# A change to a kernel

A Trainium2 kernel in Tile. Each change is traced through the code before it is run; then its result is given, and at the end why.

## The inputs

From the reference program:

~~~python
D_MODEL = 2048
BATCH = 1
SEQ = 256
DEPTH = 2
CHUNK = 64
Q_BLOCK = 128
D_MIX = D_MODEL
D_POOL = D_MIX // 2
D_DIFF = D_MIX - D_POOL
POOL_WINDOWS = (2, 4, 8, 16)
N_POOL_GROUPS = len(POOL_WINDOWS)
POOL_GROUP_DIM = D_POOL // N_POOL_GROUPS
DIFF_HEADS = 8
DIFF_V_DIM = D_DIFF // DIFF_HEADS
DIFF_QK_DIM = DIFF_V_DIM // 2
D_QK = DIFF_HEADS * 2 * DIFF_QK_DIM
D_IN = 2 * D_POOL + 2 * D_QK + 2 * D_DIFF
ROPE_THETA = 10000.0
EPS = 1e-6
NEG_INF = -1e30
kernel_name = "hybrid_pool_diffattn_sandwich_adaln"
_drawn_inputs = setup_inputs
def setup_inputs(seed: int = 0) -> dict:
    key = jax.random.key(seed)
    ks = jax.random.split(key, 20)
    f32 = jnp.float32
    nrm = lambda k, shape, s: jax.random.normal(k, shape, f32) * s
    x = jax.random.normal(ks[0], (BATCH, SEQ, D_MODEL), f32)
    c = jax.random.normal(ks[1], (BATCH, D_MODEL), f32)
    offset = jax.random.randint(ks[2], (BATCH, 1), 0, 8192, dtype=jnp.int32)
    positions = offset + jnp.arange(SEQ, dtype=jnp.int32)[None, :]
    return {
        "x": x,
        "c": c,
        "positions": positions,
        "w_ada": nrm(ks[3], (DEPTH, D_MODEL, 3 * D_MODEL), 0.1 * D_MODEL ** -0.5),
        "b_ada": nrm(ks[4], (DEPTH, 3 * D_MODEL), 0.01),
        "g_pre": 1.0 + nrm(ks[5], (DEPTH, D_MODEL), 0.02),
        "w_in": nrm(ks[6], (DEPTH, D_MODEL, D_IN), D_MODEL ** -0.5),
        "w_pool": nrm(ks[7], (DEPTH, N_POOL_GROUPS, POOL_GROUP_DIM, POOL_GROUP_DIM), POOL_GROUP_DIM ** -0.5),
        "pool_scale": 1.0 + nrm(ks[8], (DEPTH, D_POOL), 0.02),
        "lambda_q1": nrm(ks[9], (DEPTH, DIFF_QK_DIM), 0.1),
        "lambda_k1": nrm(ks[10], (DEPTH, DIFF_QK_DIM), 0.1),
        "lambda_q2": nrm(ks[11], (DEPTH, DIFF_QK_DIM), 0.1),
        "lambda_k2": nrm(ks[12], (DEPTH, DIFF_QK_DIM), 0.1),
        "subln_g": 1.0 + nrm(ks[13], (DEPTH, DIFF_V_DIM), 0.02),
        "w_out": nrm(ks[14], (DEPTH, D_MIX, D_MODEL), D_MIX ** -0.5),
        "g_post": 1.0 + nrm(ks[15], (DEPTH, D_MODEL), 0.02),
    }
def setup_inputs(seed=0):
    import zlib
    import numpy as np
    out = dict(_drawn_inputs(seed))
    spreads = {}
    factors = {'pool_scale': 3.661, 'lambda_q1': 3.883, 'subln_g': 3.893, 'g_post': 2.684}
    for name, (base, spread) in spreads.items():
        noise = np.random.default_rng([zlib.crc32(name.encode()), seed]).standard_normal(out[name].shape)
        drawn = base * np.exp(spread * noise) if base else spread * noise
        out[name] = __import__('jax').numpy.asarray(drawn.astype(out[name].dtype))
    for name, factor in factors.items():
        out[name] = (out[name] * factor).astype(out[name].dtype)
    return out
~~~

## The kernel

This version passes the check below. Parts that the changes do not touch are left out, as marked.

~~~python
import math
from contextlib import ExitStack
import numpy as np
import concourse.bass as bass
import concourse.tile as tile
from concourse import mybir
from concourse._compat import with_exitstack
F32 = mybir.dt.float32
F32R = mybir.dt.float32r
BF16 = mybir.dt.bfloat16
I32 = mybir.dt.int32
AF = mybir.ActivationFunctionType
ALU = mybir.AluOpType
AX = mybir.AxisListType
PSUM = bass.MemoryType.PSUM
DEPTH = 2
S = 256
D = 2048
P = 128
NST = S // P
KT = D // P
NB = 512
H = 8
DQK = 64
HALF = 32
# ... lines 26 to 29 left out
SCALE = 1.0 / math.sqrt(DQK)
LAM_INIT = [0.8 - 0.6 * math.exp(-0.3 * i) for i in range(DEPTH)]
INV_FREQ = (
    1.0, 0.7498942, 0.56234133, 0.4216965, 0.31622776, 0.23713736, 0.17782794, 0.13335215,
    0.1, 0.07498942, 0.056234129, 0.042169649, 0.031622775, 0.023713738, 0.017782794, 0.013335215,
    0.01, 0.0074989423, 0.0056234132, 0.0042169648, 0.0031622779, 0.0023713738, 0.0017782794, 0.0013335215,
    0.001, 0.00074989418, 0.00056234130, 0.00042169649, 0.00031622778, 0.00023713738, 0.00017782794, 0.00013335215,
)
U, GP, Q, K, V, GD = (0, 1), (2, 3), (4, 5), (6, 7), (8, 9), (10, 11)
def _pi_parts():
    hi, lo = 2 * math.pi, 2.4492935982947064e-16
    parts, rem = [], hi
    for _ in range(5):
        q = 2.0 ** (math.floor(math.log2(rem)) - 7)
        p = math.floor(rem / q) * q
        parts.append(p)
# ... lines 46 to 51 stand in the diff
        pool = lambda name, bufs, **kw: ctx.enter_context(tc.tile_pool(name=name, bufs=bufs, **kw))
        self.cp = pool("cp", 1)
        self.sp = pool("sp", 2)
        self.zp = pool("zp", 12)
        self.hp = pool("hp", 9)
        self.rawp = pool("rawp", 4)
        self.wp = pool("wp", 3)
        self.adap = pool("adap", 3)
        self.tp = pool("tp", 4)
        self.pp = pool("pp", 2)
# ... lines 62 to 73 stand in the diff
        self.pos_i = self.t(cp, [P, NST], "posi", I32)
        nc.sync.dma_start(self.pos_i, a["positions"])
        c_row = [self.t(self.adap, [1, D // 2], "ada") for _ in range(2)]
        for i in range(2):
            nc.sync.dma_start(c_row[i], a["c"][:, i * D // 2 : (i + 1) * D // 2])
        self.cols = self.t(cp, [P, DEPTH, 80], "cols")
        nc.sync.dma_start(self.cols, a["cols"])
        self.invf = self.t(cp, [P, HALF], "invf")
# ... lines 82 to 90 stand in the diff
        nc.vector.memset(self.halfpi, math.pi / 2)
        self.ind = self.t(cp, [1, P], "ind", BF16)
        nc.vector.memset(self.ind, 0.0)
        nc.vector.memset(self.ind[:, 0:CHUNK], 1.0)
        self.neg = self.t(cp, [1, CHUNK], "neg", BF16)
        nc.vector.memset(self.neg, NEG)
        self.sqj = self.t(cp, [P, NB], "sqj", BF16)
        self.cb = self.t(cp, [P, D], "cb")
        for j in range(4):
# ... lines 100 to 116 stand in the diff
        for l in range(DEPTH):
            for j in range(2):
                nc.vector.tensor_tensor(prod[:, 2 * l + j, :], lam[:, l, 2 * j, :], lam[:, l, 2 * j + 1, :], op=ALU.mult)
        dots = self.t(self.sp, [P, 2 * DEPTH], "lamdots")
        nc.vector.tensor_reduce(dots, prod, axis=AX.X, op=ALU.add)
        ex = self.t(self.sp, [P, DEPTH, 2], "lamexp")
        nc.scalar.activation(ex.rearrange("p l j -> p (l j)"), dots, AF.Exp)
        for l in range(DEPTH):
            nc.vector.scalar_tensor_tensor(
                self.nlam[:, l : l + 1], ex[:, l, 1:2], LAM_INIT[l], ex[:, l, 0:1], op0=ALU.subtract, op1=ALU.subtract
            )
    def rope_tables(self):
        nc, cp = self.nc, self.cp
        v = nc.vector
        W = NST * HALF
        ft, it = self.t(self.tp, [P, 5, W], "t2"), self.t(self.tp, [P, 2, W], "t2", I32)
        pos = self.t(cp, [P, NST], "posf")
# ... lines 134 to 136 left out
        for st in range(NST):
            v.tensor_scalar(ang[:, st * HALF : (st + 1) * HALF], self.invf, pos[:, st : st + 1], None, op0=ALU.mult)
        parts, last = _pi_parts()
        inv = 1.0 / (2 * math.pi)
        sh = 8192.0
        v.tensor_scalar(ni, ang, inv, None, op0=ALU.mult)
        v.tensor_copy(nf, ni)
        v.tensor_scalar(hi_i, nf, 1.0 / sh, None, op0=ALU.mult)
        v.tensor_copy(nh, hi_i)
        v.scalar_tensor_tensor(nl, nh, -sh, nf, op0=ALU.mult, op1=ALU.add)
        terms = [(41000.0 * sh * p, nh, sh * p) for p in parts] + [(sh / 2 * p, nl, p) for p in parts]
        terms.sort(key=lambda z: -z[0])
        for _, n, c in terms:
            v.scalar_tensor_tensor(ang, n, -c, ang, op0=ALU.mult, op1=ALU.add)
        v.tensor_scalar(ni, ang, inv, None, op0=ALU.mult)
        v.tensor_copy(nf, ni)
        for c in last:
            v.scalar_tensor_tensor(ang, nf, -c, ang, op0=ALU.mult, op1=ALU.add)
        v.scalar_tensor_tensor(mag, ang, -1.0, ang, op0=ALU.mult, op1=ALU.max)
        self.cos = [self.t(cp, [P, NST, HALF], f"cos{i}") for i in range(2)]
        self.sin = [self.t(cp, [P, NST, 2, HALF], f"sin{i}") for i in range(2)]
        cos, sin = self.cos[1], self.sin[1]
        nc.scalar.activation(cos.rearrange("p s d -> p (s d)"), mag, AF.Sin, bias=self.halfpi, scale=-1.0)
        a3 = ang.rearrange("p (s d) -> p s d", s=NST)
        nc.scalar.activation(sin[:, :, 1, :], a3, AF.Sin)
        v.tensor_scalar(sin[:, :, 0, :], sin[:, :, 1, :], -1.0, None, op0=ALU.mult)
        v.tensor_scalar(self.cos[0], cos, SCALE, None, op0=ALU.mult)
        v.tensor_scalar(self.sin[0], sin, SCALE, None, op0=ALU.mult)
    def rsqrt(self, ss, n, mul, tag):
        v = self.nc.vector
        x = self.t(self.sp, [P, n], tag + "x")
        yi = self.t(self.sp, [P, n], tag + "y", I32)
        self.rsqrt_start(x, yi, ss, mul, v)
        y = yi.bitcast(F32)
        h = self.t(self.sp, [P, n], tag + "h")
        for _ in range(3):
            v.scalar_tensor_tensor(h, y, -0.5, y, op0=ALU.mult, op1=ALU.mult)
            v.tensor_tensor(h, h, x, op=ALU.mult)
            v.scalar_tensor_tensor(y, h, 1.5, y, op0=ALU.add, op1=ALU.mult)
        return y
    def rsqrt_start(self, x, yi, ss, mul, eng):
        v = self.nc.vector
        eng.tensor_scalar(x, ss, mul, EPS, op0=ALU.mult, op1=ALU.add)
        v.tensor_scalar(yi, x.bitcast(I32), 1, None, op0=ALU.logical_shift_right)
        v.tensor_scalar(yi, yi, -1, 0x5F3759DF, op0=ALU.mult, op1=ALU.add)
    def split(self, src, shape, hi_tag, lo_tag, pool):
        nc = self.nc
        hi = self.t(pool, shape, hi_tag, F32R)
        lo = self.t(pool, shape, lo_tag, F32R)
# ... lines 186 to 200 stand in the diff
        sc = slice(16 + kt, 17 + kt)
        v.scalar_tensor_tensor(self.A[l][:, sl], m[:, 0, sc], m[:, 1, sc], self.b1[:, l, sl], op0=ALU.add, op1=ALU.add)
        v.tensor_tensor(self.A[l][:, sl], self.A[l][:, sl], self.cols[:, l, 48 + kt : 49 + kt], op=ALU.mult)
        v.scalar_tensor_tensor(self.B[l][:, sl], m[:, 0, sl], m[:, 1, sl], self.cols[:, l, sl], op0=ALU.add, op1=ALU.add)
    def gate(self, l):
        nc = self.nc
        col = self.t(self.sp, [P, KT], "gcol")
# ... lines 208 to 242 stand in the diff
                nc.tensor.matmul(
# ... lines 244 to 380 stand in the diff
        self.subln = self.t(self.cp, [P, P], "subln")
    def load_pool_weights(self, l):
# ... lines 383 to 389 stand in the diff
        for ct in range(2):
# ... lines 391 to 419 stand in the diff
            t1 = self.t(self.tp, [P, 8, 2, HALF], "rt", bufs=3)
            t2 = self.t(self.tp, [P, 8, 2, HALF], "rt", bufs=3)
            cosb = cos[:, st, :].unsqueeze(1).to_broadcast([P, 16, HALF])
            v.tensor_tensor(t1.rearrange("p g e d -> p (g e) d"), zz.rearrange("p g e d -> p (g e) d"), cosb, op=ALU.mult)
            for e in range(2):
# ... lines 425 to 482 stand in the diff
                self.sqj[:, i * P : (i + 1) * P], av[:, i * P : (i + 1) * P], AF.Square, scale=rs[:, 2 * i : 2 * i + 1],
                accum_out=ss[:, i : i + 1],
            )
        x, y, w, f = sm("arx", 4), sm("ary", 4, I32), sm("arw", 4), sm("af", 4)
        self.rsqrt_start(x, y, ss, 1.0 / P, gp)
        yf = y.bitcast(F32)
        for _ in range(3):
            gp.tensor_tensor(w, yf, yf, op=ALU.mult)
            gp.tensor_tensor(w, w, x, op=ALU.mult)
# ... lines 492 to 517 stand in the diff
            o = b[:, ct * S : (ct + 1) * S]
            bd = self.band[:, g, :]
# ... lines 520 to 528 stand in the diff
                nc.tensor.matmul(
# ... lines 530 to 592 stand in the diff
    band = np.zeros((4, S, S), np.float32)
    for g, w in enumerate(WINDOWS):
        d = s[None, :] - s[:, None]
        cnt = np.minimum(s + 1, w).astype(np.float32)
        band[g] = np.where((d >= 0) & (d < w), np.float32(1) / cnt[None, :], np.float32(0)) - np.eye(S, dtype=np.float32)
    blocks = np.concatenate([band[:, :P, :P], band[:, P:, P:], band[:, :P, P : P + 16]], axis=2)
    return {
        "invf": np.broadcast_to(np.array(INV_FREQ, np.float32), (P, HALF)),
        "ident": np.eye(P, dtype=np.float32),
        "band": blocks.transpose(1, 0, 2),
    }
def kernel(**inputs):
    import concourse.bacc as bacc
    from concourse.bass_utils import run_bass_kernel_spmd
    i = {k: np.asarray(v) for k, v in inputs.items()}
    cols = lambda v: v.reshape(DEPTH, -1, P).transpose(2, 0, 1)
    host = {
        "x": i["x"].reshape(S, D),
        "c": i["c"].reshape(1, D),
        "positions": i["positions"].reshape(NST, P).T,
        "cols": np.concatenate([cols(i["b_ada"]), cols(i["g_pre"]), cols(i["g_post"])], axis=2),
        "lam": np.stack([i[k] for k in ("lambda_q1", "lambda_k1", "lambda_q2", "lambda_k2")], axis=1).reshape(1, -1),
        "subln_g": i["subln_g"],
        "pool_scale": i["pool_scale"],
        "w_ada": i["w_ada"].transpose(0, 2, 1).reshape(DEPTH, 48, P, D),
        "w_in": i["w_in"].reshape(DEPTH, KT, P, 12, NB).transpose(0, 3, 2, 1, 4),
        "w_out": i["w_out"].reshape(DEPTH, KT, P, 4, NB).transpose(0, 3, 2, 1, 4),
        "w_pool": i["w_pool"].reshape(DEPTH, 4, 2, P, S).transpose(0, 3, 1, 2, 4).reshape(DEPTH, P, 8, S),
# ... lines 621 to 628 left out
    out = nc.dram_tensor("out_0", (S, D), F32, kind="ExternalOutput").ap()
# ... lines 630 to 632 left out
    return np.asarray(r.results[0]["out_0"]).reshape(1, S, D)
~~~

## The check

Each version is built for the chip and then run in the instruction-level simulator with its race detector on. The run must end, and the outputs must be finite and agree with the reference within bounds. A version can fail by a data race, a semaphore race, a deadlock, NaN or inf, wrong values, a read of memory that it has not written, or a refusal by the build. The simulator fills memory that was never written with NaN and refuses most reads of bytes that still belong to an earlier tile. Tile gives a tile its slot at its first write; tiles of one tag take their slots in the order in which the code first writes them, while other ready work may be reordered; a deadlock over slots is found when the kernel is built. The race detector takes semaphore waits and drains, with what follows from them, as order. Queue order serves between TensorE's matmuls and transposes, except in the row-tile case below; on another engine it does not order a compute instruction's write after an earlier compute instruction's read, whatever the distance. It also counts as data races, when nothing orders them, two engines on one PSUM bank and 32-partition quadrant, reads included; two matmuls from different row tiles of one tiling mode into one bank and quadrant; and two Pool instructions in which different Q7 cores both read or both write the same 16 partitions, the cores being counted from each operand's start partition. A wait on an engine's compute instruction covers its earlier compute instructions. Most reads of SBUF or PSUM bytes last written under another tensor's name are refused, padding included.

## Change 1, to the kernel above

~~~diff
--- before.py
+++ after.py
@@ -46,6 +46,11 @@
         rem -= p
     last = parts[:2] + [(hi - parts[0] - parts[1]) + lo]
     return parts, last
+class Unit:
+    def __init__(self, w, l, nb, k, first, last, more):
+        self.w, self.l, self.nb, self.k = w, l, nb, k
+        self.first, self.last, self.more = first, last, more
+        self.extras = []
 class Kern:
     def __init__(self, ctx, tc, a, out):
         self.tc, self.nc, self.a, self.out = tc, tc.nc, a, out
@@ -62,12 +67,14 @@
         self.accp = pool("accp", 4, space=PSUM)
         self.psp = pool("psp", 4, space=PSUM)
         self.n = 0
+        self.live = 0
     def name(self, s):
         self.n += 1
         return f"{s}{self.n}"
     def t(self, pool, shape, tag, dt=F32, **kw):
         return pool.tile(shape, dt, tag=tag, name=self.name(tag), **kw)
     def ps(self):
+        self.live += 1
         return self.t(self.psp, [P, 512], "ps")
     def setup(self):
         nc, a, cp = self.nc, self.a, self.cp
@@ -82,9 +89,6 @@
         nc.sync.dma_start(self.invf, a["invf"])
         self.ident = self.t(cp, [P, P], "ident")
         nc.sync.dma_start(self.ident, a["ident"])
-        self.x = [self.t(cp, [P, D], f"x{st}") for st in range(NST)]
-        for st in range(NST):
-            nc.sync.dma_start(self.x[st], a["x"][st * P : (st + 1) * P, :])
         self.ones = self.t(cp, [P, P], "ones")
         nc.vector.memset(self.ones, 1.0)
         self.halfpi = self.t(cp, [P, 1], "halfpi")
@@ -100,17 +104,22 @@
             b = self.ps()
             nc.tensor.matmul(b, self.ones[0:1, :], c_row[j // 2][0:1, (j % 2) * 512 : (j % 2 + 1) * 512], start=True, stop=True)
             nc.scalar.copy(self.cb[:, j * 512 : (j + 1) * 512], b)
-        self.rope_tables()
+        self.live -= 4
         self.b1 = self.t(cp, [P, DEPTH, 32], "b1")
         nc.vector.tensor_scalar(self.b1, self.cols[:, :, 16:48], 1.0, None, op0=ALU.add)
         self.mod = [self.t(cp, [P, 2, 48], f"mod{l}") for l in range(DEPTH)]
         self.A = [self.t(cp, [P, KT], f"A{l}") for l in range(DEPTH)]
         self.B = [self.t(cp, [P, KT], f"B{l}") for l in range(DEPTH)]
+    def load_x(self):
+        self.x = [self.t(self.cp, [P, D], f"x{st}") for st in range(NST)]
+        for st in range(NST):
+            self.nc.sync.dma_start(self.x[st], self.a["x"][st * P : (st + 1) * P, :])
     def late_setup(self):
         nc, a, cp = self.nc, self.a, self.cp
+        self.rope_tables()
         self.band = self.t(cp, [P, 4, 272], "band")
         nc.sync.dma_start(self.band, a["band"])
-        lam = self.t(self.adap, [P, DEPTH, 4, DQK], "ada")
+        lam = self.t(self.zp, [P, DEPTH, 4, DQK], "z")
         nc.sync.dma_start(lam.rearrange("p l v d -> p (l v d)"), a["lam"].partition_broadcast(P))
         self.nlam = self.t(cp, [P, DEPTH], "nlam")
         prod = self.t(self.tp, [P, 2 * DEPTH, DQK], "t2")
@@ -186,15 +195,28 @@
         nc.scalar.copy(hi, src)
         nc.vector.tensor_tensor(lo, src, hi.bitcast(F32), op=ALU.subtract)
         return hi, lo
-    def ada(self, l, nt):
-        nc = self.nc
-        for i in range(2):
-            c = slice(i * D // 2, (i + 1) * D // 2)
-            w = self.t(self.adap, [P, D // 2], "ada")
-            nc.sync.dma_start(w, self.a["w_ada"][l, nt][:, c])
-            nc.vector.scalar_tensor_tensor(
-                w, w, 1.0, self.cb[:, c], op0=ALU.mult, op1=ALU.mult, accum_out=self.mod[l][:, i, nt : nt + 1]
-            )
+    def ada_load(self, lead=False):
+        if self.to_load:
+            l, nt, i = self.to_load.pop(0)
+            w = self.t(self.zp, [P, D // 2], "z") if lead else self.t(self.adap, [P, D // 2], "ada")
+            self.nc.sync.dma_start(w, self.a["w_ada"][l, nt][:, i * D // 2 : (i + 1) * D // 2])
+            self.loaded.append(w)
+    def ada(self, l, nt, i, load=True):
+        w = self.loaded.pop(0)
+        self.nc.vector.scalar_tensor_tensor(
+            w, w, 1.0, self.cb[:, i * D // 2 : (i + 1) * D // 2], op0=ALU.mult, op1=ALU.mult,
+            accum_out=self.mod[l][:, i, nt : nt + 1],
+        )
+        if load:
+            self.ada_load()
+        if i and 16 <= nt < 32:
+            self.ab(l, nt - 16)
+            if nt % 2:
+                self.ready[l].append((nt - 16) // 2)
+                if l == self.l:
+                    self.side.insert(0, self.make_h(l, (nt - 16) // 2))
+        if i and nt == 47:
+            self.side.insert(0, self.gate(l))
     def ab(self, l, kt):
         v = self.nc.vector
         sl, m = slice(kt, kt + 1), self.mod[l]
@@ -208,35 +230,39 @@
         nc.vector.tensor_tensor(col, self.mod[l][:, 0, 32:48], self.mod[l][:, 1, 32:48], op=ALU.add)
         nc.vector.tensor_tensor(col, col, self.b1[:, l, 16:32], op=ALU.add)
         nc.vector.tensor_tensor(col, col, self.cols[:, l, 64:80], op=ALU.mult)
+        self.G = None
+        yield 0
+        while len(self.cat) < 4:
+            yield 0
         self.G = self.t(self.cp, [P, D], "Gw")
         for j in range(4):
+            yield 1
             b = self.ps()
             for i in range(4):
-                d = self.t(self.sp, [P, P], "gdiag")
-                nc.vector.tensor_scalar(d, self.ident, col[:, 4 * j + i : 4 * j + i + 1], None, op0=ALU.mult)
-                nc.tensor.matmul(b[:, i * P : (i + 1) * P], self.ones, d, start=True, stop=True)
+                lhs = col[:, 4 * j + i : 4 * j + i + 1].to_broadcast([P, P])
+                nc.tensor.matmul(b[:, i * P : (i + 1) * P], lhs, self.ident, start=True, stop=True)
+            yield 0
             nc.scalar.copy(self.G[:, j * 512 : (j + 1) * 512], b)
+            self.live -= 1
+        self.G_made = True
     def pre_norm(self, l):
         nc = self.nc
-        self.diag = []
+        ss = self.t(self.sp, [P, NST, 4], "xss")
         for st in range(NST):
-            ss = self.t(self.sp, [P, 4], "xss")
             for j in range(4):
                 nc.scalar.activation(
-                    self.sqj, self.x[st][:, j * 512 : (j + 1) * 512], AF.Square,
-                    accum_out=ss[:, j : j + 1],
+                    self.sqj, self.x[st][:, j * 512 : (j + 1) * 512], AF.Square, accum_out=ss[:, st, j : j + 1]
                 )
-            s1 = self.t(self.sp, [P, 1], "xs1")
-            nc.vector.tensor_reduce(s1, ss, axis=AX.X, op=ALU.add)
-            r = self.rsqrt(s1, 1, 1.0 / D, "xr")
-            d = self.t(self.cp, [P, P], f"diag{st}")
-            nc.vector.tensor_scalar(d, self.ident, r, None, op0=ALU.mult)
-            self.diag.append(d)
-        self.h = {}
+        s1 = self.t(self.sp, [P, NST], "xs1")
+        nc.vector.tensor_reduce(s1, ss, axis=AX.X, op=ALU.add)
+        r = self.rsqrt(s1, NST, 1.0 / D, "xr")
+        self.diag = [self.t(self.cp, [P, P], f"diag{st}") for st in range(NST)]
+        for st in range(NST):
+            nc.vector.tensor_scalar(self.diag[st], self.ident, r[:, st : st + 1], None, op0=ALU.mult)
     def make_h(self, l, kp):
         nc = self.nc
+        yield 1
         b = self.ps()
-        hf = self.t(self.tp, [P, 2, S], "hf", bufs=2)
         for i in range(2):
             kt = 2 * kp + i
             for st in range(NST):
@@ -244,137 +270,222 @@
                     b[:, i * S + st * P : i * S + (st + 1) * P], self.x[st][:, kt * P : (kt + 1) * P], self.diag[st],
                     start=True, stop=True,
                 )
+        yield 0
+        hf = self.t(self.tp, [P, 2, S], "hf", bufs=2)
+        for i in range(2):
+            kt = 2 * kp + i
             nc.scalar.activation(
                 hf[:, i, :], b[:, i * S : (i + 1) * S], AF.Identity,
                 bias=self.B[l][:, kt : kt + 1], scale=self.A[l][:, kt : kt + 1],
             )
+        self.live -= 1
         self.h[kp] = self.split(hf, [P, 2, S], "hhi", "hlo", self.hp)
-    def weights(self, src, k0, k1):
-        nc = self.nc
-        n = k1 - k0
-        raw = self.t(self.rawp, [P, 2, NB], "raw")
-        nc.sync.dma_start(raw[:, 0:n, :], src[:, k0:k1, :])
-        return self.split(raw, [P, 2, NB], "whi", "wlo", self.wp)
-    def mm(self, w, k0, k1, lhs, acc, first, last, sts=range(NST), more=False):
-        nc = self.nc
-        hi, lo = w
-        for kt in range(k0, k1):
-            i = kt - k0
-            lh, ll = lhs[kt // 2]
+    def load(self, u):
+        u.raw = self.t(self.rawp, [P, 2, NB], "raw")
+        self.nc.sync.dma_start(u.raw, self.a[u.w][u.l, u.nb][:, u.k : u.k + 2, :])
+    def mm(self, u, acc, sts=range(NST)):
+        nc = self.nc
+        hi, lo = u.parts
+        kw = {"skip_group_check": True} if u.more else {}
+        lh, ll = (self.h if u.w == "w_in" else self.cat)[u.k // 2]
+        for i in range(2):
             for st in sts:
                 c = slice(st * P, (st + 1) * P)
-                f = first and i == 0 and not more
-                e = last and kt == k1 - 1
-                kw = {"skip_group_check": True} if more else {}
-                nc.tensor.matmul(acc[st], lh[:, kt % 2, c], hi[:, i, :], start=f, stop=False, **kw)
-                nc.tensor.matmul(acc[st], lh[:, kt % 2, c], lo[:, i, :], start=False, stop=False, **kw)
-                nc.tensor.matmul(acc[st], ll[:, kt % 2, c], hi[:, i, :], start=False, stop=e, **kw)
+                f = u.first and i == 0 and not u.more
+                e = u.last and i == 1
+                nc.tensor.matmul(acc[st], lh[:, i, c], hi[:, i, :], start=f, stop=False, **kw)
+                nc.tensor.matmul(acc[st], lh[:, i, c], lo[:, i, :], start=False, stop=False, **kw)
+                nc.tensor.matmul(acc[st], ll[:, i, c], hi[:, i, :], start=False, stop=e, **kw)
     def accs(self):
         return [self.t(self.accp, [P, NB], "acc") for _ in range(NST)]
-    T_ADA, T_W, T_PE, V_ADA, V_LO = 2.95, 0.74, 1.3, 2.3, 0.56
-    LAT_H, AHEAD, START = 2.5, 6.0, 2
+    DEEP, RAW, ADA = 2, 4, 3
+    BANKS = 4
+    START = [2, 2]
+    RATE = {(0, 0): 0.78, (0, 1): 0.8, (1, 0): 0.8, (1, 1): 1.0}
+    ORDER = [Q[0], GD[0], K[0], GD[1], Q[1], GP[0], K[1], GP[1], V[0], U[0], U[1], V[1]]
+    def plan(self):
+        extras = []
+        for l in range(DEPTH):
+            for kt in range(KT):
+                extras += [(l, nt, i) for nt in (kt, 16 + kt) for i in range(2)]
+            extras += [(l, 32 + nt, i) for nt in range(KT) for i in range(2)]
+        self.to_load = list(extras)
+        units = []
+        lead = []
+        credit = 0.0
+        kp_at = [[None] * 8 for _ in range(DEPTH)]
+        def take(to):
+            e = extras.pop(0)
+            to.append(e)
+            if e[2] and 16 <= e[1] < 32 and e[1] % 2:
+                kp_at[e[0]][(e[1] - 16) // 2] = len(units) + 3
+        while kp_at[0][self.START[0] - 1] is None:
+            take(lead)
+        for i in range(8):
+            if kp_at[0][i]:
+                kp_at[0][i] = 0
+        for l in range(DEPTH):
+            done, ended, visits = [0] * 12, [], []
+            if l:
+                kp_at[l] = [None if t is None else 0 for t in kp_at[l]]
+            while len(ended) < 12:
+                for b in range(12):
+                    if done[b] == 8:
+                        continue
+                    av = sum(1 for t in kp_at[l] if t is not None and t <= len(units))
+                    if av <= done[b]:
+                        while kp_at[l][done[b]] is None:
+                            take(units[-1].extras)
+                        av = done[b] + 1
+                    for kp in range(done[b], av):
+                        u = Unit("w_in", l, b, 2 * kp, kp == done[b], kp == av - 1, done[b] > 0)
+                        u.end = av == 8
+                        units.append(u)
+                        credit += self.RATE[l, 0]
+                        while credit >= 1 and extras:
+                            take(u.extras)
+                            credit -= 1
+                    done[b] = av
+                    if av == 8:
+                        ended.append(b)
+            block = dict(zip(ended, self.ORDER))
+            for u in units:
+                if u.w == "w_in" and u.l == l:
+                    u.nb = block[u.nb]
+            out = [(nb, 0, 4) for nb in range(4)] + [(nb, 4, 8) for nb in (2, 3, 0, 1)]
+            for nb, k0, k1 in out:
+                if nb == 2 and k0:
+                    while extras and extras[0][0] == l:
+                        take(units[-2].extras)
+                for kp in range(k0, k1):
+                    last = kp == k1 - 1 and (k1 == 8 or nb < 2)
+                    u = Unit("w_out", l, nb, 2 * kp, kp == 0 or kp == k0 and nb < 2, last, nb < 2 and k0 > 0)
+                    u.end = kp == 7
+                    units.append(u)
+                    credit += self.RATE[l, 1]
+                    while credit >= 1 and extras:
+                        take(u.extras)
+                        credit -= 1
+            while l + 1 < DEPTH and kp_at[l + 1][self.START[l + 1] - 1] is None:
+                take(units[-9].extras)
+        return lead, units
     def run(self):
-        self.log = []
+        lead, self.units = self.plan()
+        self.loaded, self.side = [], []
+        self.ready = [[] for _ in range(DEPTH)]
+        self.l = 0
+        self.h, self.cat = {}, {}
+        self.at, self.needs, self.pairs, self.turning = 0, {}, 0, False
         self.setup()
-        self.dma_t, self.pe_t, self.dve_t = 8.0, 0.0, 8.0
-        self.extras = []
-        for l in range(DEPTH):
-            for kt in range(0, KT, 2):
-                self.extras += [(l, kt), (l, 16 + kt), (l, kt + 1), (l, 17 + kt)]
-            self.extras += [(l, 32 + i) for i in range(KT)]
-        self.kt_time = [[None] * KT for _ in range(DEPTH)]
+        n = len(lead)
+        for i in range(n + self.ADA):
+            if i == 3:
+                self.load_x()
+            self.ada_load(i < n)
+        for u in self.units[: self.RAW]:
+            self.load(u)
+        for i, e in enumerate(lead):
+            if i == 5:
+                self.pre_norm(0)
+            self.ada(*e, load=False)
+            self.advance()
+        while self.side:
+            self.advance()
+        for i in range(self.DEEP):
+            self.split_unit(i)
         for l in range(DEPTH):
             self.layer(l)
-    def note_extra(self):
-        l, nt = self.extras.pop(0)
-        self.dma_t += self.T_ADA
-        self.dve_t = max(self.dve_t, self.dma_t + 2) + self.V_ADA
-        if 16 <= nt < 32:
-            self.kt_time[l][nt - 16] = self.dve_t + self.LAT_H
-        return ("ada", l, nt)
-    def room(self):
-        return self.extras and self.dma_t + self.T_ADA <= self.pe_t - self.AHEAD and self.dve_t <= self.pe_t - 2
-    def note_unit(self, n):
-        self.dma_t = max(self.dma_t, self.pe_t - 12) + self.T_W * n
-        self.dve_t = max(self.dve_t, self.dma_t + 2) + self.V_LO * n
-        self.pe_t = max(self.pe_t, self.dve_t + 1) + self.T_PE * n
-    def plan(self, l):
-        steps, ended, done = [], [], [0] * 12
-        while len(self.kt_time[l]) and self.kt_time[l][self.START - 1] is None:
-            steps.append(self.note_extra())
-        self.pe_t = max(self.pe_t, self.kt_time[l][self.START - 1])
-        while len(ended) < 12:
-            for i in range(12):
-                if done[i] == KT:
-                    continue
-                av = lambda: sum(1 for t in self.kt_time[l] if t is not None and t <= self.pe_t) // 2 * 2
-                while av() <= done[i]:
-                    if self.kt_time[l][done[i] + 1] is None:
-                        steps.append(self.note_extra())
-                    else:
-                        self.pe_t = max(self.pe_t, self.kt_time[l][done[i] + 1])
-                a = av()
-                steps.append(("visit", i, done[i], a))
-                for k in range(done[i], a, 2):
-                    while self.room():
-                        steps.append(self.note_extra())
-                    steps.append(("unit", i, k))
-                    self.note_unit(2)
-                self.log.append((l, i, done[i], a, round(self.pe_t), round(self.dma_t), round(self.dve_t), 96 - len(self.extras)))
-                done[i] = a
-                if a == KT:
-                    ended.append(i)
-        return steps, ended
-    def do_ada(self, l, nt):
-        self.ada(l, nt)
-        if 16 <= nt < 32:
-            self.ab(l, nt - 16)
-            if l == self.l and nt % 2:
-                self.make_h(l, (nt - 16) // 2)
-    ORDER = [GD[0], GD[1], GP[0], GP[1], U[0], U[1], Q[0], K[0], V[0], Q[1], K[1], V[1]]
+    def split_unit(self, i):
+        if i < len(self.units):
+            u = self.units[i]
+            u.parts = self.split(u.raw, [P, 2, NB], "whi", "wlo", self.wp)
+            if i + self.RAW < len(self.units):
+                self.load(self.units[i + self.RAW])
+    def advance(self):
+        for g in list(self.side):
+            if g not in self.needs:
+                self.step(g)
+            while g in self.needs and self.live + abs(self.needs[g]) <= self.BANKS:
+                self.step(g)
+                if self.needs.get(g, 0) >= 0:
+                    break
+    def step(self, g):
+        try:
+            self.needs[g] = next(g)
+        except StopIteration:
+            self.needs.pop(g, None)
+            self.side.remove(g)
+    def drain(self, cond):
+        while not cond():
+            self.advance()
+    def slot(self):
+        i = self.at
+        u = self.units[i]
+        self.split_unit(i + self.DEEP)
+        if self.after:
+            self.after.pop(0)()
+        key = (u.w, u.nb)
+        if u.first and key not in self.acc:
+            self.preload(i)
+        nxt = self.units[i + 1] if i + 1 < len(self.units) else None
+        if nxt and u.last and nxt.first and nxt.w == u.w and nxt.l == u.l and nxt.more:
+            self.preload(i + 1)
+        self.mm(u, self.acc[key])
+        self.at += 1
+    def beside(self, u):
+        self.advance()
+        for e in u.extras:
+            self.ada(*e)
+    def preload(self, i):
+        u = self.units[i]
+        self.acc[u.w, u.nb] = acc = self.accs()
+        if u.more:
+            z = self.z if u.w == "w_in" else self.y
+            for st in range(NST):
+                self.nc.scalar.copy(acc[st], z[u.nb][:, st, :])
     def layer(self, l):
         self.l = l
-        self.pre_norm(l)
+        if l:
+            self.pre_norm(l)
+            self.h = {}
+            for kp in self.ready[l]:
+                self.side.append(self.make_h(l, kp))
+            self.drain(lambda: self.ready[l][0] in self.h)
         self.load_small(l)
-        self.done = {nb: 0 for nb in range(12)}
-        self.z = {}
-        self.cat, self.side = {}, []
-        steps, ended = self.plan(l)
-        block = {i: nb for i, nb in zip(ended, self.ORDER)}
-        acc = None
-        for n, s in enumerate(steps):
-            if s[0] == "ada":
-                self.do_ada(*s[1:])
-            elif s[0] == "visit":
-                nb, k0, k1 = block[s[1]], s[2], s[3]
-                acc = self.accs()
-                if k0:
-                    for st in range(NST):
-                        self.nc.scalar.copy(acc[st], self.z[nb][:, st, :])
-            else:
-                k = s[2]
-                if k // 2 not in self.h:
-                    self.make_h(l, k // 2)
-                self.mm(self.weights(self.a["w_in"][l, nb], k, k + 2), k, k + 2, self.h, acc, k == k0, k + 2 == k1, more=k0 > 0)
-                self.side_step()
-                if k + 2 == k1:
-                    self.end_visit(l, nb, k0, k1, acc)
-                    if n > 12 and not hasattr(self, "band"):
-                        self.late_setup()
+        self.done = set()
+        self.z, self.y, self.acc, self.after = {}, {}, {}, []
+        self.cat = {}
+        self.G_made = False
+        n = 0
+        while self.units[self.at].w == "w_in":
+            u = self.units[self.at]
+            self.drain(lambda: u.k // 2 in self.h)
+            self.slot()
+            if u.last:
+                self.after.append(lambda u=u: self.end_visit(u))
+            self.beside(u)
+            n += 1
+            if n == 4:
+                if l == 0:
+                    self.late_setup()
+                self.load_pool_weights(l)
+        while self.after:
+            self.after.pop(0)()
         self.tail(l)
-    def end_visit(self, l, nb, k0, k1, acc):
-        nc = self.nc
-        if k0 == 0:
+    def end_visit(self, u):
+        nc, nb = self.nc, u.nb
+        acc = self.acc.pop(("w_in", nb))
+        if u.k // 2 == 0 or nb not in self.z:
             self.z[nb] = self.t(self.zp, [P, NST, NB], "z")
         z = self.z[nb]
-        self.done[nb] = k1
-        if k1 == KT and nb in Q + K:
+        if u.end and nb in Q + K:
             self.rope(nb, acc)
         else:
             for st in range(NST):
-                nc.scalar.activation(z[:, st, :], acc[st], AF.Silu if nb in GP + GD and k1 == KT else AF.Copy)
-        if k1 == KT:
-            self.finished(l, nb)
+                nc.scalar.activation(z[:, st, :], acc[st], AF.Silu if nb in GP + GD and u.end else AF.Copy)
+        if u.end:
+            self.done.add(nb)
+            self.finished(u.l, nb)
     def load_small(self, l):
         nc = self.nc
         self.wps = self.t(self.cp, [P, 8, S], "Gw")
@@ -383,7 +494,7 @@
         nc = self.nc
         nc.sync.dma_start(self.subln, self.a["subln_g"][l : l + 1, :].partition_broadcast(P))
         nc.sync.dma_start(self.wps, self.a["w_pool"][l])
-        psb = self.t(self.adap, [P, 1024], "ada")
+        psb = self.t(self.zp, [P, 1024], "z")
         nc.sync.dma_start(psb, self.a["pool_scale"][l : l + 1, :].partition_broadcast(P))
         nc.gpsimd.tensor_scalar(self.subln, self.subln, 1.0 - LAM_INIT[l], None, op0=ALU.mult)
         pb = psb.rearrange("p (g d) -> p g d", g=4)
@@ -391,29 +502,22 @@
             w = self.wps.rearrange("p (g c) d -> p g c d", g=4)[:, :, ct, :]
             nc.gpsimd.tensor_tensor(w, w, pb, op=ALU.mult)
     def finished(self, l, nb):
-        if nb == GD[0]:
-            self.load_pool_weights(l)
         if nb in GD:
             z = self.z[nb]
             for st in range(NST):
                 zz = z[:, st, :].rearrange("p (h d) -> p h d", h=4)
                 self.nc.gpsimd.tensor_tensor(zz, zz, self.subln.unsqueeze(1).to_broadcast([P, 4, P]), op=ALU.mult)
-        done = {b for b in self.done if self.done[b] == KT}
         for b in range(2):
-            if nb in (U[b], GP[b]) and {U[b], GP[b]} <= done:
+            if nb in (U[b], GP[b]) and {U[b], GP[b]} <= self.done:
                 self.side += [self.pool_group(l, 2 * b), self.pool_group(l, 2 * b + 1)]
-            if nb in (Q[b], K[b], V[b], GD[b]) and {Q[b], K[b], V[b], GD[b]} <= done:
+            if nb in (Q[b], K[b], V[b], GD[b]) and {Q[b], K[b], V[b], GD[b]} <= self.done:
                 self.side += [self.heads(l, 2 * b), self.heads(l, 2 * b + 1)]
-    def side_step(self):
-        while self.side:
-            g = self.side.pop(0)
-            if next(g, "end") != "end":
-                self.side.insert(min(1, len(self.side)), g)
-                self.dve_t += 1.5
-                return
     def rope(self, nb, acc):
         nc, v = self.nc, self.nc.vector
         z = self.z[nb]
+        self.drain(lambda: not self.turning)
+        self.turning = True
+        rot = []
         cos, sin = (x[0 if nb in Q else 1] for x in (self.cos, self.sin))
         for st in range(NST):
             zz = acc[st].rearrange("p (g e d) -> p g e d", e=2, d=HALF)
@@ -425,58 +529,81 @@
                 sb = sin[:, st, e, :].unsqueeze(1).to_broadcast([P, 8, HALF])
                 v.tensor_tensor(t2[:, :, e, :], zz[:, :, 1 - e, :], sb, op=ALU.mult)
             v.tensor_tensor(t1, t1, t2, op=ALU.add)
-            t1 = t1.rearrange("p g e d -> p (g e d)")
-            b = self.ps()
-            for h in range(4):
-                nc.tensor.transpose(b[:, h * P : (h + 1) * P], t1[:, h * P : (h + 1) * P], self.ident)
-            nc.scalar.copy(z[:, st, :], b)
+            rot.append(t1.rearrange("p g e d -> p (g e d)"))
+        def turn():
+            for st in range(NST):
+                yield 1
+                b = self.ps()
+                for h in range(4):
+                    nc.tensor.transpose(b[:, h * P : (h + 1) * P], rot[st][:, h * P : (h + 1) * P], self.ident)
+                yield 0
+                nc.scalar.copy(z[:, st, :], b)
+                self.live -= 1
+            self.turning = False
+        self.side.insert(0, turn())
     def heads(self, l, hp):
         nc, v, gp = self.nc, self.nc.vector, self.nc.gpsimd
         blk, h0 = hp // 2, 2 * (hp % 2)
         qT, kT, vz, gz = (self.z[i[blk]] for i in (Q, K, V, GD))
         sm = lambda tag, n, dt=F32: self.t(self.sp, [P, n], tag, dt)
         nm, s, rs = sm("nm", 8), sm("s", 8), sm("rs", 8)
-        p = []
+        while self.pairs >= 2:
+            yield 0
+        self.pairs += 1
+        p, bank = [], {}
         for h in range(2):
-            p0 = self.t(self.tp, [P, 2, P], "t1")
-            p1 = self.t(self.tp, [P, 2, S], "t2")
-            p.append((p0, p1))
+            yield -2 if h else 2
             c = slice((h0 + h) * P, (h0 + h + 1) * P)
             for m in range(2):
-                b = self.ps()
+                bank[h, m] = b = self.ps()
                 r = slice(m * DQK, (m + 1) * DQK)
                 for t, o in ((0, b[:, 0:P]), (1, b[:, P : 3 * P])):
                     nk = (t + 1) * P
                     nc.tensor.matmul(o, qT[r, t, c], kT[r, 0 : t + 1, c], start=True, stop=False)
                     nc.tensor.matmul(o[:, nk - CHUNK : nk], self.ind, self.neg, start=False, stop=True)
-                    i = 4 * h + 2 * t + m
-                    e = slice(i, i + 1)
-                    v.tensor_reduce(nm[:, e], o, axis=AX.X, op=ALU.max, negate=True)
-                    nc.scalar.activation(p[h][t][:, m, :], o, AF.Exp, bias=nm[:, e], accum_out=s[:, e])
-            yield
+            yield 0
+            p0 = self.t(self.tp, [P, 2, P], "t1")
+            p1 = self.t(self.tp, [P, 2, S], "t2")
+            p.append((p0, p1))
+            for m in range(2):
+                b = bank[h, m]
+                parts = ((0, b[:, 0:P]), (1, b[:, P : 3 * P]))
+                e = [slice(4 * h + 2 * t + m, 4 * h + 2 * t + m + 1) for t in range(2)]
+                for t, o in parts:
+                    v.tensor_reduce(nm[:, e[t]], o, axis=AX.X, op=ALU.max, negate=True)
+                for t, o in parts:
+                    nc.scalar.activation(p[h][t][:, m, :], o, AF.Exp, bias=nm[:, e[t]], accum_out=s[:, e[t]])
+                self.live -= 1
         v.reciprocal(rs, s)
         s2 = s.rearrange("p (j m) -> p j m", m=2)
         r2 = rs.rearrange("p (j m) -> p j m", m=2)
         co = sm("co", 4)
         v.scalar_tensor_tensor(co, s2[:, :, 0], self.nlam[:, l : l + 1], r2[:, :, 1], op0=ALU.mult, op1=ALU.mult)
-        av = self.ps()
         for h in range(2):
-            bt = self.ps()
             for t in range(2):
                 q = p[h][t]
                 a = co[:, 2 * h + t : 2 * h + t + 1]
                 v.scalar_tensor_tensor(q[:, 0, :], q[:, 1, :], a, q[:, 0, :], op0=ALU.mult, op1=ALU.add)
+        yield 2
+        bt = [self.ps() for _ in range(2)]
+        for h in range(2):
+            for t in range(2):
                 for j in range(t + 1):
-                    nc.tensor.transpose(bt[:, (t + j) * P : (t + j + 1) * P], q[:, 0, j * P : (j + 1) * P], self.ident)
+                    nc.tensor.transpose(bt[h][:, (t + j) * P : (t + j + 1) * P], p[h][t][:, 0, j * P : (j + 1) * P], self.ident)
+        self.pairs -= 1
+        yield 0
+        av = self.ps()
+        for h in range(2):
             aT = self.t(self.pp, [P, 3, P], "aT")
-            nc.scalar.copy(aT.rearrange("p i q -> p (i q)"), bt[:, 0 : 3 * P])
+            nc.scalar.copy(aT.rearrange("p i q -> p (i q)"), bt[h][:, 0 : 3 * P])
+            self.live -= 1
             hs = slice((h0 + h) * P, (h0 + h + 1) * P)
             o = av[:, 2 * h * P : (2 * h + 1) * P]
             nc.tensor.matmul(o, aT[:, 0, :], vz[:, 0, hs], start=True, stop=True)
             o = av[:, (2 * h + 1) * P : (2 * h + 2) * P]
             nc.tensor.matmul(o, aT[:, 1, :], vz[:, 0, hs], start=True, stop=False)
             nc.tensor.matmul(o, aT[:, 2, :], vz[:, 1, hs], start=False, stop=True)
-            yield
+        yield 0
         ss = sm("ass", 4)
         for i in range(4):
             nc.scalar.activation(
@@ -492,26 +619,31 @@
             gp.tensor_scalar(w, w, -0.5, 1.5, op0=ALU.mult, op1=ALU.add)
             gp.tensor_tensor(yf, yf, w, op=ALU.mult)
         gp.tensor_tensor(f, yf, r2[:, :, 0], op=ALU.mult)
-        yield
+        yield 0
+        yield 0
         for i in range(4):
             h, t = i // 2, i % 2
             g = gz[:, t, (h0 + h) * P : (h0 + h + 1) * P]
             v.scalar_tensor_tensor(g, av[:, i * P : (i + 1) * P], f[:, i : i + 1], g, op0=ALU.mult, op1=ALU.mult)
-        self.make_cat(gz, h0, 4 + hp)
-        yield
+        self.live -= 1
+        yield from self.make_cat(gz, h0, 4 + hp)
     def make_cat(self, z, c0, kp):
         nc = self.nc
+        yield 1
         b = self.ps()
         for i in range(2):
             for st in range(NST):
                 nc.tensor.transpose(
                     b[:, i * S + st * P : i * S + (st + 1) * P], z[:, st, (c0 + i) * P : (c0 + i + 1) * P], self.ident
                 )
+        yield 0
+        self.live -= 1
         self.cat[kp] = self.split(b.rearrange("p (i s) -> p i s", i=2), [P, 2, S], "hhi", "hlo", self.hp)
     def pool_group(self, l, g):
         nc = self.nc
         half, gg = g // 2, g % 2
         u, gp = self.z[U[half]], self.z[GP[half]]
+        yield 1
         b = self.ps()
         for ct in range(2):
             c = slice((2 * gg + ct) * P, (2 * gg + ct + 1) * P)
@@ -520,9 +652,11 @@
             nc.tensor.matmul(o[:, P:S], u[:, 1, c], bd[:, P : 2 * P], start=True, stop=False)
             nc.tensor.matmul(o[:, P : P + 16], u[:, 0, c], bd[:, 2 * P : 2 * P + 16], start=False, stop=True)
             nc.tensor.matmul(o[:, 0:P], u[:, 0, c], bd[:, 0:P], start=True, stop=True)
+        yield 0
         pt = self.t(self.tp, [P, 2, S], "hf", bufs=2)
         nc.scalar.copy(pt.rearrange("p c s -> p (c s)"), b)
-        yield
+        self.live -= 1
+        yield 1
         m = self.ps()
         for st in range(NST):
             for ct in range(2):
@@ -530,63 +664,51 @@
                     m[:, st * S : (st + 1) * S], pt[:, ct, st * P : (st + 1) * P], self.wps[:, 2 * g + ct, :],
                     start=ct == 0, stop=ct == 1,
                 )
+        yield 0
         zz = gp[:, :, gg * S : (gg + 1) * S]
         nc.vector.tensor_tensor(zz, m.rearrange("p (t d) -> p t d", t=2), zz, op=ALU.mult)
-        yield
-        self.make_cat(gp, 2 * gg, g)
-        yield
+        self.live -= 1
+        yield from self.make_cat(gp, 2 * gg, g)
     def tail(self, l):
         nc, v = self.nc, self.nc.vector
-        while self.extras and self.extras[0][0] == l:
-            self.do_ada(*self.note_extra()[1:])
-        self.gate(l)
-        acc, y = {}, {}
-        yss = [self.t(self.sp, [P, 4], f"yss{st}") for st in range(NST)]
-        def part(nb, k0, k1, side=False):
-            more = k0 > 0 and nb not in acc
-            if nb not in acc:
-                acc[nb] = self.accs()
-                if more:
-                    for st in range(NST):
-                        nc.scalar.copy(acc[nb][st], y[nb][:, st, :])
-            for k in range(k0, k1, 2):
-                while self.room():
-                    self.do_ada(*self.note_extra()[1:])
-                self.note_unit(2)
-                w = self.weights(self.a["w_out"][l, nb], k, k + 2)
-                self.mm(w, k, k + 2, self.cat, acc[nb], k == 0, k + 2 == (k1 if nb < 2 else KT), more=more)
-                if side:
-                    self.side_step()
-        def out(nb):
+        y = self.y
+        yss = self.t(self.sp, [P, NST, 4], "yss")
+        def keep(nb):
+            acc = self.acc.pop(("w_out", nb))
             y[nb] = self.t(self.zp, [P, NST, NB], "z")
             for st in range(NST):
-                nc.scalar.activation(self.sqj[:, 0:NB], acc[nb][st], AF.Square, accum_out=yss[st][:, nb : nb + 1])
-                v.tensor_tensor(y[nb][:, st, :], acc[nb][st], self.G[:, nb * NB : (nb + 1) * NB], op=ALU.mult)
-        while self.side and len(self.cat) < 4:
-            self.side_step()
-        for nb in range(4):
-            part(nb, 0, 8, side=True)
-            if nb < 2:
-                y[nb] = self.t(self.zp, [P, NST, NB], "z")
-                for st in range(NST):
-                    nc.scalar.copy(y[nb][:, st, :], acc[nb][st])
-                del acc[nb]
-        while self.side:
-            self.side_step()
-        for nb in (2, 3, 0, 1):
-            part(nb, 8, KT)
-            out(nb)
+                nc.scalar.copy(y[nb][:, st, :], acc[st])
+        def out(nb):
+            acc = self.acc.pop(("w_out", nb))
+            y[nb] = self.t(self.zp, [P, NST, NB], "z")
+            for st in range(NST):
+                nc.scalar.activation(self.sqj[:, 0:NB], acc[st], AF.Square, accum_out=yss[:, st, nb : nb + 1])
+                v.tensor_tensor(y[nb][:, st, :], acc[st], self.G[:, nb * NB : (nb + 1) * NB], op=ALU.mult)
+        while self.at < len(self.units) and (self.units[self.at].w, self.units[self.at].l) == ("w_out", l):
+            u = self.units[self.at]
+            self.drain(lambda: u.k // 2 in self.cat)
+            if u.end:
+                self.drain(lambda: self.G_made)
+            self.slot()
+            if u.end:
+                self.after.append(lambda nb=u.nb: out(nb))
+            elif u.last:
+                self.after.append(lambda nb=u.nb: keep(nb))
+            self.beside(u)
+        while self.after:
+            self.after.pop(0)()
+        s1 = self.t(self.sp, [P, NST], "ys1")
+        v.tensor_reduce(s1, yss, axis=AX.X, op=ALU.add)
+        r = self.rsqrt(s1, NST, 1.0 / D, "yr")
         for st in range(NST):
-            s1 = self.t(self.sp, [P, 1], "ys1")
-            v.tensor_reduce(s1, yss[st], axis=AX.X, op=ALU.add)
-            r = self.rsqrt(s1, 1, 1.0 / D, "yr")
             for nb in range(4):
                 c = slice(nb * NB, (nb + 1) * NB)
-                v.scalar_tensor_tensor(self.x[st][:, c], y[nb][:, st, :], r, self.x[st][:, c], op0=ALU.mult, op1=ALU.add)
+                v.scalar_tensor_tensor(self.x[st][:, c], y[nb][:, st, :], r[:, st : st + 1], self.x[st][:, c], op0=ALU.mult, op1=ALU.add)
                 if l == DEPTH - 1:
                     nc.sync.dma_start(self.out[st * P : (st + 1) * P, c], self.x[st][:, c])
 @with_exitstack
 def tile_trunk(ctx: ExitStack, tc: tile.TileContext, a, out):
+    ctx.enter_context(tc.manual_schedule())
     Kern(ctx, tc, a, out).run()
 def _constants():
     s = np.arange(S)
~~~

### Trace

**1. Hunks in order.**
- `Unit` class, `self.live`, and `ps()` counting live "ps" banks (`psp`, 4 bufs).
- `x` loads move to `load_x`. `rope_tables` moves to `late_setup`. `lam` and `psb` move from tag "ada" to "z" (`zp`, 12).
- `ada` splits into `ada_load` and `ada`. Lead tiles use "z", the rest "ada" (3).
- `gate` becomes a generator with a zero-step `lhs`. It writes `G` in tag "Gw" (`cp`, 1), shared with `wps`.
- `pre_norm` is batched to `[P, NST]`. `make_h` becomes a generator.
- `load`, `mm`, `plan`, `slot` and `preload` touch "raw" (4), "whi"/"wlo" (3) and "acc" (4).
- - In `rope` the nested `turn`, and `heads`, `pool_group` and `make_cat`, are now generators that yield a bank need.
- `tail` is rewritten, and `manual_schedule` is entered.

**2. Lead count.** Extras per `kt` are four half-rows. `kp_at[0][1]` is set by `(0,19,1)`, the 16th. So 16 lead tiles go to "z" and three to "ada". `loaded` is a FIFO: `ada` pops in the same order, and each later `ada` loads one more. Two of the three "ada" tiles reuse slots after `c_row`, whose matmuls stand in `setup`.

**3. Can 16 "z" loads in 12 slots hang?** Loads 13 to 16 are written before any `self.ada(*e, load=False)`. Load 13 needs tile 0 free, and that takes the Vector op on tile 0. The op needs only DMA 1 and `cb`, both earlier, and sits on another engine. The sync queue stalls at load 13 while Vector goes on. `x`, read by `pre_norm(0)` at i=5, is queued after three loads, ahead of the stall. With order kept per engine there is no cycle. Only a slot allocator that walks one global order would stop here. No printed line shows which kind `manual_schedule` is, so a risk remains.

**4. Plan, layer 0.** Rate 0.78 brings kp2 to kp7 at units 14, 24, 34, 45, 55 and 65. First-round visits end at 2, 4, 6, 8, 10, 12, 14, 17, 20, 23, 26, 30. The second round ends at 67. The third ends blocks b0 to b11 at 71, 75, 78, 81, 84, 87, 89, 91, 93, 94, 95, 96, with no forced take. Credit is then 74.88. The 80th extra falls on the 7th `w_out` unit, where the gate enters `side`.

**5. Plan, layer 1.** Credit after 128 units is 100.48, so 20 extras of layer 1 are taken. kp0 and kp1 are ready and `self.ready[l][0]` exists. The blocks end in the order b5 to b11, then b0 to b4, at 64, 69, 74, 78, 82, 85, 88, 90, 92, 94, 95, 96. The last extra falls on unit 95 (0.48 + 0.8·95 = 76.48).

**6. Does `G` overtake `wps`?** `while len(self.cat) < 4` counts any cats, heads included, while the single "Gw" slot still belongs to `wps` until all four pool groups have read it. In layer 0 the gate starts at unit 7, and the drain before unit 4 has put kp3 in `cat`. Units 1 to 4 have drained kp0 to kp3, so every `wps` read is traced.

Layer 1 needs the advances by hand:
- After unit 93: heads 0 and 1 take their first banks, live 4.
- After 94: both do exp and refill, live 4.
- After 95: both release, pools 0 and 1 take a bank each, live 2. The gate enters at the front.
- After 96: heads 0 takes `bt` (live 4), pools 0 and 1 copy out, pools 2 and 3 start, live 4.
- Advance 5: pool 0 reads `wps`. Advance 6: pool 1. Advance 7: pool 2. Advance 8: heads 0 frees `av`, heads 1 takes `bt`, pool 0 transposes, pool 2 frees, pool 3 reads `wps`.

No `cat` entry exists at advance 8. The gate passes later, so the order holds for these rates. In layer 1 `wps` is written at n=4, after every `out` has read the old `G`.

**7. PSUM "ps" slots.** In heads, `av = self.ps()` can make a fifth name while `bt` is held. Its first write follows the copy of `bt[0]`, that tile's last read, so a slot is free. `yield -2` refills only if live+2 ≤ 4. States that hold banks next need 0, so a drain always moves.

**8. Small slots.** `pairs` allows two heads before transposes, matching four "t1" and four "t2". A third head writes its "rs" two advances after the first head's transposes at the soonest. The first head's last use of `rs` falls in that same advance, and it stands earlier in `side`. "rt" holds `t1`, `t1` and one `t2`: exactly 3, and `self.drain(lambda: not self.turning)` empties them first.

**9. Accumulators.** `slot` pops the previous `end_visit` before `preload(i + 1)`, so at most two pairs are live. In `w_out`, `keep(0)` and `keep(1)` precede blocks 2 and 3, whose pairs stay open until kp7. `out(2)` precedes the preload of block 0, and `out(3)` that of block 1. Does a preload followed by `start=False` add? Per the Trainium skill's PSUM page, ScalarE writes leave `has_written` alone and a matmul adds where the bit is set. Full-width matmuls set all 512 columns of every acc bank in the first visits, so it adds.

**10. Weights.** `split_unit(i + 2)` comes before `mm(i)`: three "whi" live. Raw i+4 is written after raw i is split. `u.nb` is reassigned before any load. The `kt` halves match `lh[:, i, c]`.

**11. "hp" and "z".** Eight `h` plus one spare. Cats begin after all `w_in` units are traced. `lam` and `psb` are read at once and free their slots before the twelve `z` fill. `keep(0)` comes after the pool groups release `U`. The final outs come after all heads.

**12. Gate algebra.** out[m,n] = Σ_k col[k]·I[k,n] = col[n], as ones·diag gave. The stationary operand steps partitions in dim 0 and 0 in the free dim. The skill's dim 0 rule is met; its fast-load step range concerns non-fp32. Nothing printed refuses it.

**13. Norms and attention.** Reducing `[P, NST, 4]` on X gives `[P, NST]`, and `r[:, st : st + 1]` picks the row. Both reduces now precede the exps, with the same operands. The K turn finishes several units before V ends, so heads read rotated `z`.

**14. Weighing.** Values, banks and slots close. The riskiest new access is `G` over `wps`, closed by the advance count in step 6. The open doubt is step 3, a build-time slot deadlock if scheduling is globally ordered. The per-engine reading has no cycle, so the forecast is that the version passes.

Verdict before the run: it passes the check (chance of passing: 66 in 100).

### Result

The version deadlocked.

~~~text
DeadlockException: Deadlock detected!
Tile raw664_3044 (needed by I-3045, InstDMACopy from kernel.py::285) is waiting for a slot of tag 'raw' of pool 'rawp' (bufs=4); all of that tag's slots are held by raw561_2594, raw567_2620, raw583_2673, raw597_2740.
Tile hf611_2825 (needed by I-2826, InstTensorCopy from kernel.py::657) is waiting for a slot of tag 'hf' of pool 'tp' (bufs=2); all of that tag's slots are held by hf609_2821, hf610_2823.
Tile ps621_2843 (needed by I-2845, InstMatmult from kernel.py::592) is waiting for a slot of tag 'ps' of pool 'psp' (bufs=4); all of that tag's slots are held by ps606_2804, ps607_2811, ps619_2835, ps620_2836.
If the tiles on a line above must be live at the same time, raise bufs= for their tag or give some of them another tag.
  line 752, in kernel: with tile.TileContext(nc) as tc:
~~~

## Trying a fix

The first fault is on tag 'hf' (bufs=2): hf611 is the third `pt` of `pool_group`, while hf609 and hf610 are unread. At the end of layer 0, pools 0 to 3 each hold a bank beside two waiting heads. In the next advance all four trace `nc.scalar.copy(pt...)`, so `live` falls to 0, and both heads then take `bt`: ps619, ps620, then ps621. Banks ps606 and ps607 are freed only by the copies of pools 2 and 3. Those need the `m` matmuls of pools 0 and 1, traced after ps621's transposes: a cycle. raw664 follows. The added `yield 1` before `m` sets it off. A repair must cap groups holding `pt` at two, as `pairs` does for heads. That delays reads of `wps`, so here `gate` is made to await the four pool cats, not any four.

~~~diff
--- before.py
+++ after.py
@@ -233,5 +233,5 @@
         self.G = None
         yield 0
-        while len(self.cat) < 4:
+        while not {0, 1, 2, 3} <= set(self.cat):
             yield 0
         self.G = self.t(self.cp, [P, D], "Gw")
@@ -377,4 +377,5 @@
         self.h, self.cat = {}, {}
         self.at, self.needs, self.pairs, self.turning = 0, {}, 0, False
+        self.pools = 0
         self.setup()
         n = len(lead)
@@ -644,4 +645,7 @@
         half, gg = g // 2, g % 2
         u, gp = self.z[U[half]], self.z[GP[half]]
+        while self.pools >= 2:
+            yield 0
+        self.pools += 1
         yield 1
         b = self.ps()
@@ -665,4 +669,5 @@
                     start=ct == 0, stop=ct == 1,
                 )
+        self.pools -= 1
         yield 0
         zz = gp[:, :, gg * S : (gg + 1) * S]
~~~

A third `pt` is now written only after an earlier group's `m` matmuls are traced, so two 'hf' slots suffice. A waiting group holds no bank, and heads never wait for pools, so `drain` still moves. `keep(0)` follows the drain for cat 3, so 'z' slots free in time, and `G` now follows every read of `wps`. No space is added. The run stopped at build time, so a race or value fault may still be hidden. Chance of passing: 62 in 100.

The patched version passed the check.

The run confirms that the cap and the new `gate` condition together pass, with no second fault; neither was tested alone, and the patched version was not run on a chip. The patch cures the fault. It gives up early first matmuls of a third and fourth group. "The added `yield 1`" is wrong: a bare `yield` stood there. "A repair must cap" is too strong: the message itself offers more slots for the tag or another tag, and neither was tried. "heads never wait for pools" is false: `self.live` makes them wait for pool-held banks. `heads` still has no explicit wait for `turn`.

## Why change 1 failed

A Tile tag has `bufs` slots. With each engine's order kept as written, a write that needs a slot waits for the last readers of the tile that holds it, on whatever engine they stand. The build deadlocks where those readers, for every one of that tag's slots, stand in a queue behind work that waits, directly or through other tiles, for that same write. Readers traced later are not a fault in themselves: the 16 lead loads into 12 "z" slots are all traced before their first reader, and the patched version, which keeps them, passed. The slot rule comes from the code and the message. That `tc.manual_schedule()` keeps the order is read from its name; no printed line defines it. Before the change, `side_step` reinserted a generator at `min(1, len(self.side))`, so about two advanced in turn; `advance` now visits all of them.

On a chip. The build stops while the instructions are being ordered, so no program exists and nothing reaches a chip.

The trace in hindsight. Step 8, "Small slots", counted "t1", "t2", "rs" and "rt" and never `hf`, though `bufs=2` is printed in `pool_group`. Step 7 concluded "a drain always moves" from `self.live` alone. That shows that the Python generators advance, not that the traced instructions can take their SBUF slots.

Step 6 walked the pool groups advance by advance only in layer 1 and only for `wps`. The risk follows from its own list: in advance 5 pool 0 reads, and by the rules of `advance` pools 2 and 3 then copy out while pool 1 is unread, which makes three live `hf` tiles against two slots. In layer 0 it stopped at the order of traced reads. The patched version delays the later pool groups, so step 6's advance count no longer guards `G`; the new condition in `gate` does that directly.

Step 3 placed its remaining doubt on the 16 lead tiles in "z"; the message names no `z` tile. Step 14's "Values, banks and slots close" was false for `hf`, and its claim that the per-engine reading has no cycle rested on the "z" loads alone.

To carry over. When straight-line helpers become interleaved generators under a fixed issue order, count for every tag how many tiles can be written before their readers are issued. Where the count exceeds `bufs`, check that no reader stands behind work that waits for the blocked write. A guard that counts only PSUM banks does not bound an SBUF tag such as `hf` that is held across a yield.
